# A change to a kernel

A Trainium2 kernel in raw Bass. Each change is traced through the code before it is run; then its result is given, and at the end why.

## The inputs

From the reference program:

~~~python
D_MODEL = 2048
BATCH = 1
SEQ = 256
DEPTH = 1
N_MIXERS = 4
HEAD_DIM = 128
N_HEADS = D_MODEL // HEAD_DIM
Q_BLOCK = 128
EPS = 1e-6
FOX_FGATE_BIAS = 2.0
MLA_Q_RANK = 512
MLA_KV_RANK = 512
MLA_NOPE = 128
MLA_ROPE = 64
MLA_V = 128
ROPE_THETA = 10000.0
SGU_CHUNK = 128
SGU_WIDTH = D_MODEL
SGU_GROUP_DIM = 128
SGU_GROUPS = SGU_WIDTH // SGU_GROUP_DIM
D_FF = 5632
CONV_WIDTH = 3
CHUNK = 64
HG_HEADS = 8
HG_DK = 128
HG_DV = 128
HG_WIDTH = HG_HEADS * HG_DV
AT_HEADS = 16
AT_DH = 64
AT_WIDTH = AT_HEADS * AT_DH
LEFT_CHUNKS = 8
BAND = (LEFT_CHUNKS + 1) * CHUNK
REL_CLIP = 256
N_REL = 2 * REL_CLIP + 1
D_FF_2 = 4 * D_MODEL
N_BRANCH = 2
D_IN = 4 * HG_WIDTH + 3 * AT_WIDTH + N_BRANCH * D_MODEL
SPLIT_POINTS = (HG_WIDTH, 2 * HG_WIDTH, 3 * HG_WIDTH, 4 * HG_WIDTH,
                4 * HG_WIDTH + AT_WIDTH, 4 * HG_WIDTH + 2 * AT_WIDTH, 4 * HG_WIDTH + 3 * AT_WIDTH)
_drawn_inputs = setup_inputs
def setup_inputs(seed=0):
    out = dict(first_inputs(seed))
    for name, value in second_inputs(seed + 1).items():
        if name != "x":
            out[name + "_2"] = value
    return out
def setup_inputs(seed=0):
    import zlib
    import numpy as np
    out = dict(_drawn_inputs(seed))
    spreads = {}
    factors = {'ffn_conv_b': 7.111,
     'hg_norm_w_2': 25.502,
     'rel_bias_2': 24.554,
     'norm_mix_w_2': 6.469,
     'norm_mlp_w_2': 16.437,
     'norm_final_w_2': 7.393}
    for name, (base, spread) in spreads.items():
        noise = np.random.default_rng([zlib.crc32(name.encode()), seed]).standard_normal(out[name].shape)
        drawn = base * np.exp(spread * noise) if base else spread * noise
        out[name] = __import__('jax').numpy.asarray(drawn.astype(out[name].dtype))
    for name, factor in factors.items():
        out[name] = (out[name] * factor).astype(out[name].dtype)
    return out
~~~

## The kernel

This version passes the check below. Parts that the changes do not touch are left out, as marked.

~~~python
from contextlib import ExitStack
import numpy as np
import concourse.bass as bass
from concourse import mybir
ALU = mybir.AluOpType
ACT = mybir.ActivationFunctionType
AX_X = mybir.AxisListType.X
F32 = mybir.dt.float32
F32R = mybir.dt.float32r
U8 = mybir.dt.uint8
P = 128
T = 256
TT = T // P
D = 2048
KT = D // P
EPS = 1e-6
BIG = 1e30
CW = 512
JT = CW // P
RING = 4
AHEAD = RING - 1
SLOT_K = 2
SPC = KT // SLOT_K
NCH = D // CW
FOX_H = 16
GROUPS = FOX_H // JT
D_FF = 5632
# ... lines 28 to 37 left out
C_ID, C_MIRROR, C_CAUSAL, C_BAND, C_SEL, C_AUG, C_END = 0, 128, 256, 512, 768, 784, 790
G_MIX, G_FFN, G_MIX2, G_MLP2, G_FQ, G_FK, G_LB, G_END = 0, 16, 32, 48, 64, 65, 66, 82
def constants():
# ... lines 41 to 48 left out
    rows = np.arange(P) // FOX_H
    for col, group, v in ((0, 0, 1), (1, 1, 1), (2, 2, 1), (2, 3, 1), (3, 2, 1), (4, 3, 1), (5, 0, -1), (5, 1, -1)):
# ... lines 51 to 61 left out
class Chain:
    def __init__(self, eng, sem):
        self.eng, self.sem, self.base, self.n = eng, sem, 0, 0
    def link(self, ins):
        ins.then_inc(self.sem, 1)
        self.n += 1
        self.eng.wait_ge(self.sem, self.base + self.n)
# ... lines 69 to 74 left out
def build_program(nc, a, out):
    with ExitStack() as ctx:
        def sb(name, shape, dt=F32):
            return ctx.enter_context(nc.sbuf_tensor(name, shape, dt))
        def sem(name):
            return ctx.enter_context(nc.semaphore(name))
        raw = sb("raw", [P, RING, SLOT_K * CW])
        w_hi = sb("w_hi", [P, RING, SLOT_K * CW], F32R)
        w_lo = sb("w_lo", [P, RING, SLOT_K * CW], F32R)
        A_hi, A_lo = sb("A_hi", [P, KT, T], F32R), sb("A_lo", [P, KT, T], F32R)
        B_hi, B_lo = sb("B_hi", [P, KT, T], F32R), sb("B_lo", [P, KT, T], F32R)
        C_hi, C_lo = sb("C_hi", [P, JT, T], F32R), sb("C_lo", [P, JT, T], F32R)
        resid = sb("resid", [P, TT, D])
        const = sb("const", [P, C_END])
        levels = sb("levels", [P, LEVELS, P], U8)
        gain = sb("gain", [P, G_END])
        conv = sb("conv", [P, 4, 2 * D_FF // P])
# ... lines 92 to 96 left out
        ident = const[:, C_ID:C_ID + P]
        def unit(k):
            return scratch[:, k, :]
# ... lines 100 to 105 left out
        fq_scale = small[:, 44:45]
# ... lines 107 to 111 left out
        lb_tmp = small[:, 74:98]
        f_bias = small[:, 98:114]
        mean_t = small[:, 130:138]
        wait_slot = small[:, 143:144]
        acc = ctx.enter_context(nc.psum_tensor("acc", [P, 8, CW], F32))
        BK = [(0, 1), (2, 3), (4, 5), (6, 7)]
        D1_BANKS = [BK[0], BK[1], BK[0], BK[3]]
        D2_BANKS, D2_LAST = [BK[1], BK[3], BK[0], BK[1]], [BK[0], BK[3], BK[1], BK[0]]
        turn_ps = acc[:, 4:6, :].rearrange("p b c -> p (b c)")
        pair3 = acc[:, 6:8, :].rearrange("p b c -> p (b c)")
        landed = [sem(f"landed{i}") for i in range(RING)]
# ... lines 123 to 128 stand in the diff
        product, gated_hi, squared, merge_read = sem("product"), sem("gated_hi"), sem("squared"), sem("merge_read")
        hg_gated = sem("hg_gated")
        out_sent, hg_gain_in, levels_made = sem("out_sent"), sem("hg_gain_in"), sem("levels_made")
        tabs_turned, tabs_kept, f_turned = sem("tabs_turned"), sem("tabs_kept"), sem("f_turned")
        f_hi, f_lo = sem("f_hi"), sem("f_lo")
        z1_half, z1_first = sem("z1_half"), sem("z1_first")
        turned, turn_act, turn_dve = sem("turned"), sem("turn_act"), sem("turn_dve")
        squares, sums, rstd_ready = sem("squares"), sem("sums"), sem("rstd_ready")
        z1_out, res1_out, up1_out, down1_out = sem("z1_out"), sem("res1_out"), sem("up1_out"), sem("down1_out")
        z2_out, merged_out, res2_out = sem("z2_out"), sem("merged_out"), sem("res2_out")
        up2_out, down2_out = sem("up2_out"), sem("down2_out")
        head_sums, head_rstd, head_normed = sem("head_sums"), sem("head_rstd"), sem("head_normed")
        f_log, log_f, cum_turned, cum_kept = (
            sem("f_log"), sem("log_f"), sem("cum_turned"), sem("cum_kept"))
        gates_row, qk_turned, qk_kept = sem("gates_row"), sem("qk_turned"), sem("qk_kept")
        scored, masked, exped, probs = sem("scored"), sem("masked"), sem("exped"), sem("probs")
        probs_turned, probs_kept, mixed = sem("probs_turned"), sem("probs_kept"), sem("mixed")
        mixed_hi, mixed_lo = sem("mixed_hi"), sem("mixed_lo")
        gate_sig, gated = sem("gate_sig"), sem("gated")
        zeroed, filled = sem("zeroed"), sem("filled")
        lv_ready, lv_done, lv_kept = sem("lv_ready"), sem("lv_done"), sem("lv_kept")
        hg_mixed, hg_square, hg_sums, hg_rstd, hg_normed = (
            sem("hg_mixed"), sem("hg_square"), sem("hg_sums"), sem("hg_rstd"), sem("hg_normed"))
        hg_sig, gate2_sig = sem("hg_sig"), sem("gate2_sig")
        final_ready, gained = [sem("final_ready0"), sem("final_ready1")], sem("gained")
        act_self, dve_self, pool_self = sem("act_self"), sem("dve_self"), sem("pool_self")
# ... lines 155 to 172 left out
        TN_X, TN_RES1, TN_FFN1, TN_DOWN1 = 0, 4, 8, 8 + 2 * FFN1
# ... lines 174 to 212 left out
                    if p == 2 * j + at[kind]]
        stage_q, stage_k = unit(0), unit(1)
        v_sb, sq_sb = unit(2), unit(3)
        qT, kT = unit(4)[:, 0:T], unit(4)[:, T:2 * T]
        cum_l, cum_t = unit(5)[:, 0:T], unit(5)[:, T:2 * T]
        logf = unit(5)[:, 2 * T:3 * T].rearrange("p (t c) -> p t c", t=TT)
        until = unit(5)[:, 3 * T:4 * T]
        fw_raw = unit(6)[:, 0:256]
        f_lin = unit(6)[0:FOX_H, 320:320 + T]
        f_logit, f_abs = unit(6)[:, 256:288], unit(6)[:, 288:320]
        fw_hi, fw_lo = (c[:, 0, :].rearrange("p (k n) -> p k n", k=KT) for c in (C_hi, C_lo))
# ... lines 224 to 229 stand in the diff
        q2T, k2T = unit(6)[:, 0:T], unit(6)[:, T:3 * T].rearrange("p (u t) -> p u t", u=2)
        h_q, h_k, run, rest = unit(4), unit(5), unit(6), unit(7)
        h_v, h_g = unit(8), unit(9)
        Z = [unit(10), unit(11)]
        near, far = unit(12), unit(13)[:, 0:CW]
        GATE_U = [8, 9, 10, 11, 12, 13, 14, 4]
        gain_out = scratch[:, 4:6, :].rearrange("p u c -> p (u c)")
        @block.sync
        def _(sp):
            x = a["x"].rearrange("b (t p) d -> p (b t) d", p=P)
            def load(R, p, w, row, col, wait=True):
                ring = p % RING
                if wait:
                    sp.wait_ge(w_lo_ready, RING * R + p - AHEAD)
                src = w[row:row + SLOT_K * P, bass.ds(col, CW)].rearrange("(k p) n -> p k n", p=P)
                sp.dma_start(raw[:, ring, :].rearrange("p (k n) -> p k n", k=SLOT_K), src).then_inc(landed[ring], 16)
            def fox_body(R, g, first=False):
# ... lines 247 to 256 stand in the diff
            for p, (c, k) in enumerate(OUT1):
                load(R2, p, a["wo1"], k * SLOT_K * P, c * CW)
            def ups1(R, i):
                for k in range(2):
                    for s in range(SPC):
                        load(R, k * SPC + s, a["up1"], s * SLOT_K * P, i * CW + k * D_FF)
            def downs(R, p0, w, i):
                for n in range(NCH):
                    for s in range(JT // SLOT_K):
                        rows = w[bass.ds(i * CW + s * SLOT_K * P, SLOT_K * P), n * CW:(n + 1) * CW]
                        p = p0 + n * (JT // SLOT_K) + s
                        sp.wait_ge(w_lo_ready, RING * R + p - AHEAD)
                        sp.dma_start(raw[:, p % RING, :].rearrange("p (k n) -> p k n", k=SLOT_K),
                                     rows.rearrange("(k p) n -> p k n", p=P)).then_inc(landed[p % RING], 16)
# ... lines 271 to 296 left out
            for k in range(2 * TT):
                t, v = k % 2, slice(k // 2 * D // 2, (k // 2 + 1) * D // 2)
                sp.wait_ge(final_ready[t], k // 2 + 1)
                sp.dma_start(o[:, t, v], resid[:, t, v]).then_inc(out_sent, 16)
            sp.wait_ge(out_sent, 2 * TT * 16)
        @block.tensor
        def _(pe):
            def gemm(R, p, hi, lo, kp, banks, first, last, late=None, half=None):
                pe.wait_ge(w_lo_ready, RING * R + p + 1)
                ring = p % RING
                for t in range(TT):
                    if late and t == 1:
                        pe.wait_ge(*late)
                    for kk in range(SLOT_K):
                        kt = kp * SLOT_K + kk
                        wh, wl = (w[:, ring, kk * CW:(kk + 1) * CW] for w in (w_hi, w_lo))
# ... lines 313 to 315 left out
                        m = pe.matmul(o, lo[:, kt, ts], wh, start=False, stop=last and kk == SLOT_K - 1)
                    if half and t == 0:
                        m.then_inc(half, 1)
                m.then_inc(slot_done, 1)
            def turn(src, n):
                pe.wait_ge(turn_act, n)
                pe.wait_ge(turn_dve, n)
                for j in range(JT):
                    for t in range(TT):
                        m = pe.transpose(turn_ps[:, j * T + t * P:j * T + (t + 1) * P], src(t, j), ident)
                m.then_inc(turned, 1)
            def halves(u):
# ... lines 328 to 347 stand in the diff
                    pe.wait_ge(f_lo, 1)
                    pe.wait_ge(tabs_kept, 1)
                    o = acc[0:FOX_H, 6, 0:T]
                    for kt in range(KT):
                        pe.matmul(o, fw_hi[:, kt, :], A_hi[:, kt, :], start=kt == 0, stop=False)
                        pe.matmul(o, fw_lo[:, kt, :], A_hi[:, kt, :], start=False, stop=False)
                        m = pe.matmul(o, fw_hi[:, kt, :], A_lo[:, kt, :], start=False, stop=kt == KT - 1)
                    m.then_inc(f_turned, 1)
                if p == 11:
                    pe.wait_ge(f_kept, 1)
                    for t in range(TT):
                        m = pe.transpose(acc[:, 6, T + t * FOX_H:T + (t + 1) * FOX_H], f_lin[:, t * P:(t + 1) * P],
# ... lines 360 to 363 left out
            def cumulate():
# ... lines 365 to 367 left out
                pe.matmul(acc[:, 7, P:T], logf[:, 1, :], until[:, 0:P], start=False, stop=True).then_inc(cum_turned, 1)
# ... lines 369 to 381 left out
            def fox_step(kind, g, j):
# ... lines 383 to 397 left out
                if kind == "mix":
# ... lines 399 to 403 left out
                    pe.matmul(acc[:, 5, P:T], v(1, j), pT[:, T:T + P], start=False, stop=True).then_inc(mixed, 1)
            def fox_pass(R, g, first=False):
                for p in range(3 * SPC):
                    if first:
                        first_steps(p)
                    else:
                        for kind, j in fox_steps(p):
                            fox_step(kind, g - 1, j)
                    c, s = divmod(p, SPC)
                    late = None
                    if s == 0 and c == 0 and not first:
                        pe.wait_ge(z1_first, 3 * g)
# ... lines 416 to 421 stand in the diff
            with pe.Fori(2, GROUPS) as g:
                fox_pass(R1 + F1 * g, g)
            for p, (c, k) in enumerate(OUT1):
                for kind, j in fox_steps(p, last=True):
                    fox_step(kind, GROUPS - 1, j)
                for m in range(NCH - 1):
                    if p == OUT1_END[m] + 2:
                        pe.wait_ge(res1_out, m + 1)
                        pe.wait_ge(mixed_lo, FOX_H)
                        turn(chunk_of_resid(m), TN_RES1 + m)
                late = None
# ... lines 433 to 438 left out
                if p == 0:
                    pe.wait_ge(mixed_lo, FOX_H - JT)
                if p == 12:
                    pe.wait_ge(mixed_lo, FOX_H)
                gemm(R2, p, B_hi, B_lo, k, BK[c % 2], k == 0, k == SPC - 1, late)
            def ups1(R, i, first=False):
                for p in range(2 * SPC):
                    c, s = divmod(p, SPC)
                    if first:
                        if p == 0:
                            pe.wait_ge(res1_out, 3)
                            pe.wait_ge(turn_dve, TN_RES1 + 3)
# ... lines 451 to 453 left out
                        if p == 6:
                            pe.wait_ge(turn_dve, TN_RES1 + 4)
# ... lines 456 to 492 left out
            def level(g, k):
# ... lines 494 to 498 left out
                elif k == 0:
                    pe.wait_ge(turn_dve, TN_HG + 3 * g + 2)
                    pe.wait_ge(turn_act, TN_HG + 3 * g + 2)
# ... lines 502 to 526 left out
            def at_step(kind, g, j):
                n = FOX_H + 8 * g + j
                pair = FOX_H + 4 * g + j // 2
                if kind == "turn_qk":
                    pe.wait_ge(z2_out, 8 + 6 * g + 2)
                    pe.wait_ge(qk_kept, pair)
                    pe.wait_ge(turn_dve, TN_HG + 6)
                    pe.wait_ge(turn_act, TN_HG + 6)
# ... lines 535 to 562 left out
            for p in range(Z2 * SPC):
# ... lines 564 to 583 left out
                if p == 0:
                    pe.wait_ge(down1_out, 4 * FFN1 - 1)
                    pe.wait_ge(turn_dve, TN_DOWN1 + 3)
                if p == 6:
                    pe.wait_ge(turn_dve, TN_DOWN1 + 4)
# ... lines 589 to 592 left out
            for p in range(NCH * SPC):
# ... lines 594 to 597 left out
                if p == 0:
                    pe.wait_ge(z2_out, Z2 - 1)
                    pe.wait_ge(turn_dve, TN_HG + 6)
                if p == H:
                    pe.wait_ge(z2_out, Z2)
                    pe.wait_ge(mixed_lo, FOX_H + AT_H // 2)
# ... lines 604 to 606 left out
            for p in range(NCH * SPC):
# ... lines 608 to 614 left out
                if p == 0:
                    pe.wait_ge(turn_dve, TN_MERGE + 3)
                if p == 6:
                    pe.wait_ge(turn_dve, TN_MERGE + 4)
# ... lines 619 to 624 left out
            def ups2(R, i, first=False):
                for p in range(SPC):
                    if first:
                        if p == 0:
                            pe.wait_ge(res2_out, 3)
                            pe.wait_ge(turn_dve, TN_RES2 + 3)
# ... lines 631 to 633 left out
                        if p == 6:
                            pe.wait_ge(turn_dve, TN_RES2 + 4)
# ... lines 636 to 656 left out
        def _(act):
            chain = Chain(act, act_self)
            def split(R, p):
                q = p + AHEAD
                act.wait_ge(landed[q % RING], 16 * (R + q // RING + 1))
                if not (isinstance(R, int) and R + q // RING == 0):
                    act.wait_ge(slot_done, RING * R + p)
                act.activation(w_hi[:, q % RING, :], raw[:, q % RING, :], ACT.Copy).then_inc(w_hi_ready, 1)
            def evacuate(dst, banks, scale, after, done, func=ACT.Copy, half=None, first=None):
                for t in range(TT):
                    if half and t == 0:
                        act.wait_ge(*half)
                    elif not half and t == 0 or half and t == 1:
                        act.wait_ge(slot_done, after)
# ... lines 671 to 673 left out
                m.then_inc(done, 1)
            def square(k, c):
                act.wait_ge(squares, NCH * k + c)
                for t in range(TT):
                    m = act.activation(junk[:, :], resid[:, t, c * CW:(c + 1) * CW], ACT.Square, scale=D ** -0.5,
                                       accum_out=ssq[:, t * NCH + c:t * NCH + c + 1])
                    if t < TT - 1:
                        chain.link(m)
                m.then_inc(squares, 1)
            def operand(n, hi, kt, g=None):
                act.wait_ge(turned, n + 1)
                if g is None:
                    m = act.activation(hi[:, kt:kt + JT, :].rearrange("p k t -> p (k t)"), turn_ps, ACT.Copy)
                else:
                    for j in range(JT):
                        m = act.activation(hi[:, kt + j, :], turn_ps[:, j * T:(j + 1) * T], ACT.Copy,
                                           scale=gain[:, g + kt + j:g + kt + j + 1])
                m.then_inc(turn_act, 1)
            def softmax(n, buf):
                act.wait_ge(masked, n + 1)
                for t in range(TT):
                    v = prob[:, buf, t * P:t * P + (t + 1) * P]
                    m = act.activation(v, v, ACT.Exp, scale=-1.0, bias=least[:, 2 * buf + t:2 * buf + t + 1],
                                       accum_out=psums[:, 2 * buf + t:2 * buf + t + 1])
                m.then_inc(exped, 1)
            def keep_probs(n):
                act.wait_ge(probs_turned, n + 1)
                act.wait_ge(mixed, n)
                act.activation(pT[:, :], acc[:, 7, 0:3 * P], ACT.Copy).then_inc(probs_kept, 1)
            def keep_mix(n, nth, dst):
# ... lines 704 to 736 stand in the diff
                    act.wait_ge(rstd_ready, 1)
                if p == 8:
                    act.wait_ge(lb_shift, 1)
                    act.activation(lb_tmp[:, 0:16], lb_tmp[:, 0:16], ACT.Exp).then_inc(lb_exp, 1)
                if p == 9:
                    act.wait_ge(f_turned, 1)
                    act.activation(f_lin, acc[0:FOX_H, 6, 0:T], ACT.Copy).then_inc(f_kept, 1)
                if p == 12:
                    act.wait_ge(f_z, 1)
                    chain.link(act.activation(f_abs, f_logit, ACT.Abs))
# ... lines 747 to 752 stand in the diff
                    act.dma_start(hg_gain[:, :], a["hg_gain"].partition_broadcast(P)).then_inc(hg_gain_in, 16)
            def fox_step(kind, g, j):
                n = JT * g + j
                if kind == "turn_qk":
                    act.wait_ge(qk_turned, n + 1)
                    act.wait_ge(scored, n)
                    act.activation(qT, acc[:, 4, 0:T], ACT.Copy, scale=fq_scale)
                    act.activation(kT, acc[:, 4, T:2 * T], ACT.Copy, scale=gain[:, G_FK:G_FK + 1]).then_inc(qk_kept, 1)
                if kind == "score":
                    softmax(n, j % 2)
                if kind == "turn_p":
# ... lines 764 to 792 left out
            def conv_tap(i, half, dst, n):
                act.wait_ge(turned, n + 1)
                for j in range(JT):
                    col = JT * i + j + half * (D_FF // P)
                    m = act.activation(dst[:, j * T:(j + 1) * T], turn_ps[:, j * T:(j + 1) * T], ACT.Identity,
                                       scale=conv[:, 2, bass.ds(col, 1)], bias=conv[:, 3, bass.ds(col, 1)])
                m.then_inc(turn_act, 1)
            def conv_value(i):
                conv_tap(i, 1, u_T, TN_FFN1 + 2 * i + 1)
            def gated_value(i, hi=C_hi):
                act.wait_ge(product, i + 1)
                act.activation(hi[:, 0:JT, :].rearrange("p k t -> p (k t)"), u_T, ACT.Copy).then_inc(gated_hi, 1)
            def ups1(R, i, first=False):
                for p in range(2 * SPC):
# ... lines 807 to 811 left out
                    if not first and p == 1:
                        act.wait_ge(slot_done, RING * R)
# ... lines 814 to 816 left out
                    if p == 10:
# ... lines 818 to 820 left out
                        act.wait_ge(turn_dve, TN_FFN1 + 2 * i + 1)
                        act.activation(s_T, g_T, ACT.Sigmoid).then_inc(gate_sig, 1)
                    if p % SPC == SPC - 1:
                        if not (first and p < SPC):
                            act.wait_ge(turned, TN_FFN1 + 2 * i + p // SPC)
# ... lines 826 to 846 left out
            def keep_z2(c):
                after = RING * R4 + SPC * (c + 1)
                banks = BK[c % 2]
                if c < 8:
                    g, k = divmod(c, 4)
                    if k == 0 and g:
                        act.wait_ge(turned, TN_HG + 1)
                    if k == 1 and g:
                        act.wait_ge(turned, TN_HG + 2)
# ... lines 856 to 860 left out
                    if k == 3:
                        act.wait_ge(turn_dve, TN_HG + 3 * g + 2)
                        act.wait_ge(z2_out, c + 1)
                        act.activation(unit(14), h_g, ACT.Sigmoid).then_inc(hg_sig, 1)
                elif 8 <= c < 11 or 14 <= c < 17:
                    g, k = divmod(c - 8, 6)
                    if k < 2:
                        act.wait_ge(*((qk_turned, FOX_H + 4) if g else (turned, TN_HG + 5)))
                        evacuate((stage_q, stage_k)[k], banks, rstd, after, z2_out)
                    else:
                        act.wait_ge(slot_done, after)
                        act.wait_ge(*((mixed, FOX_H + 8) if g else (zeroed, 1)))
# ... lines 873 to 878 left out
                else:
                    if c == 11:
                        act.wait_ge(turned, TN_HG + 6)
                        act.wait_ge(hg_normed, 2)
                    if c == 21:
                        act.wait_ge(scored, FOX_H + AT_H)
# ... lines 885 to 903 left out
            for p in range(Z2 * SPC):
# ... lines 905 to 910 left out
                if step:
                    g, kind, k = step
                    if kind in ("turn_q", "turn_f"):
                        f = kind == "turn_f"
                        act.wait_ge(turned, TN_HG + 3 * g + f + 1)
                        act.wait_ge(turn_dve, TN_HG + 3 * g + f)
# ... lines 917 to 919 left out
                        act.activation(unit(14), turn_ps, ACT.Sigmoid).then_inc(turn_act, 1)
                    if kind == "mix":
                        act.wait_ge(hg_mixed, g + 1)
                        act.wait_ge(hg_gated, g + 1)
                        act.activation(unit(14), pair3, ACT.Square, scale=P ** -0.5).then_inc(hg_square, 1)
# ... lines 925 to 949 left out
            def ups2(R, i, first=False):
                for p in range(SPC):
# ... lines 952 to 956 left out
                    if not first and p == 2:
                        act.wait_ge(slot_done, RING * R)
                        operand(TN_FFN2 + i - 1, C_hi, 0)
                if not first:
                    act.wait_ge(turned, TN_FFN2 + i)
# ... lines 962 to 981 left out
            for k in range(2):
                v = resid[:, 1, k * D // 2:(k + 1) * D // 2]
                act.activation(v, v, ACT.Copy, scale=rstd[:, 1:2]).then_inc(final_ready[1], 1)
        @block.vector
        def _(dve):
            chain = Chain(dve, dve_self)
            f32 = lambda ap: ap.bitcast(F32)
            def split(R, p):
                q = p + AHEAD
                dve.wait_ge(w_hi_ready, RING * R + q + 1)
                dve.tensor_tensor(w_lo[:, q % RING, :], raw[:, q % RING, :], f32(w_hi[:, q % RING, :]),
                                  ALU.subtract).then_inc(w_lo_ready, 1)
            def operand(n, hi, lo, kt, g=None):
                dve.wait_ge(turn_act, n + 1)
                if g is None:
                    m = dve.tensor_tensor(flat(lo[:, kt:kt + JT, :]), turn_ps, f32(flat(hi[:, kt:kt + JT, :])), ALU.subtract)
                else:
                    for j in range(JT):
                        m = dve.scalar_tensor_tensor(
                            out=lo[:, kt + j, :], in0=turn_ps[:, j * T:(j + 1) * T],
                            scalar=gain[:, g + kt + j:g + kt + j + 1], in1=f32(hi[:, kt + j, :]),
                            op0=ALU.mult, op1=ALU.subtract)
                m.then_inc(turn_dve, 1)
            def flat(v):
                return v.rearrange("p k t -> p (k t)")
            def sum_squares(k):
                dve.wait_ge(squares, NCH * (k + 1))
                dve.tensor_reduce(ssum, ssq.rearrange("p (t c) -> p t c", t=TT), AX_X, ALU.add).then_inc(sums, 1)
            def add_chunk(c, banks, after, done):
                dve.wait_ge(slot_done, after)
                v = resid[:, :, c * CW:(c + 1) * CW]
                dve.tensor_tensor(v, v, acc[:, banks[0]:banks[1] + 1, :], ALU.add).then_inc(done, 1)
            def heads_of(u):
                return u.rearrange("p (h d) -> p h d", d=P)
            def mask_scores(n, buf, mask):
                dve.wait_ge(scored, n + 1)
                dve.memset(wait_slot, 0.0)
                for t in range(TT):
                    v = slice(t * P, t * P + (t + 1) * P)
                    m = dve.tensor_tensor_reduce(
                        out=prob[:, buf, v], in0=acc[:, 6, v], in1=const[:, mask + (1 - t) * P:mask + 2 * P],
                        scale=1.0, scalar=3e38, op0=ALU.add, op1=ALU.min,
                        accum_out=least[:, 2 * buf + t:2 * buf + t + 1])
                m.then_inc(masked, 1)
                dve.wait_ge(exped, n + 1)
                chain.link(dve.reciprocal(precip[:, 2 * buf:2 * buf + 2], psums[:, 2 * buf:2 * buf + 2]))
                for t in range(TT):
                    v = prob[:, buf, t * P:t * P + (t + 1) * P]
                    m = dve.tensor_scalar(v, v, precip[:, 2 * buf + t:2 * buf + t + 1], None, ALU.mult)
                m.then_inc(probs, 1)
# ... lines 1032 to 1055 stand in the diff
                if p == 9:
                    dve.wait_ge(lb_exp, 1)
                    chain.link(dve.tensor_tensor(lb_tmp[:, 16:24], lb_tmp[:, 0:8], lb_tmp[:, 8:16], ALU.add))
                    chain.link(dve.reciprocal(lb_tmp[:, 16:24], lb_tmp[:, 16:24]))
                    chain.link(dve.tensor_tensor(lbnd, lb_tmp[:, 0:8], lb_tmp[:, 16:24], ALU.mult))
                    chain.link(dve.tensor_scalar(one_lb, lbnd, -1.0, 1.0, ALU.mult, ALU.add))
                if p == 11:
                    dve.wait_ge(f_in, 32)
                    dve.wait_ge(f_turned, 2)
                    dve.wait_ge(rstd_ready, 1)
                    for t in range(TT):
                        v = slice(t * FOX_H, (t + 1) * FOX_H)
                        m = dve.scalar_tensor_tensor(out=f_logit[:, v], in0=acc[:, 6, T:T + TT * FOX_H][:, v],
                                                     scalar=rstd[:, t:t + 1], in1=f_bias, op0=ALU.mult, op1=ALU.add)
                    m.then_inc(f_z, 1)
                if p == 13:
                    dve.wait_ge(f_log, 1)
                    for k in range(4):
                        m = dve.scalar_tensor_tensor(out=logf[:, :, k * FOX_H:(k + 1) * FOX_H],
                                                     in0=f_logit.rearrange("p (t h) -> p t h", t=TT), scalar=0.0,
                                                     in1=f_abs.rearrange("p (t h) -> p t h", t=TT),
# ... lines 1077 to 1082 stand in the diff
                    for k, v in enumerate((cum_l, cum_r)):
                        c = C_AUG + 3 * k
                        chain.link(dve.tensor_scalar(cum_t, f32(cum_hi), const[:, c:c + 1], const[:, c + 2:c + 3],
                                                     ALU.mult, ALU.add))
                        m = dve.scalar_tensor_tensor(out=v, in0=f32(cum_lo), scalar=const[:, c + 1:c + 2], in1=cum_t,
                                                     op0=ALU.mult, op1=ALU.add)
                        if k == 0:
                            chain.link(m)
                    m.then_inc(cum_kept, 1)
            def head_squares(u, nth):
                dve.wait_ge(z1_out, nth)
                chain.link(dve.scalar_tensor_tensor(out=sq_sb, in0=u, scalar=1.0 / P, in1=u,
                                                    op0=ALU.mult, op1=ALU.mult))
                dve.tensor_reduce(head_ss, heads_of(sq_sb), AX_X, ALU.add).then_inc(head_sums, 1)
            def head_norm(u, nth):
                dve.wait_ge(head_rstd, nth)
                dve.tensor_tensor(heads_of(u), heads_of(u), head_rs.unsqueeze(2).to_broadcast([P, 2 * JT, P]),
                                  ALU.mult).then_inc(head_normed, 1)
# ... lines 1101 to 1138 left out
            def conv_taps(i, half, dst, n):
                dve.wait_ge(turn_act, n + 1)
                for d in (1, 2):
                    for j in range(JT):
                        col = JT * i + j + half * (D_FF // P)
# ... lines 1144 to 1149 left out
                m.then_inc(turn_dve, 1)
            def value_steps(step, i, hi=C_hi, lo=C_lo):
# ... lines 1152 to 1155 left out
                if step == 2:
                    dve.wait_ge(gated_hi, i + 1)
                    dve.tensor_tensor(flat(lo[:, 0:JT, :]), u_T, f32(flat(hi[:, 0:JT, :])), ALU.subtract).then_inc(gated, 1)
            def gated_product(i):
                dve.wait_ge(turn_dve, TN_FFN1 + 2 * i + 2)
                dve.tensor_tensor(u_T, u_T, g_T, ALU.mult).then_inc(product, 1)
# ... lines 1162 to 1197 left out
            def make_level(g, k):
                h = 1 << (k - 1)
                z = blocks_of(Z[k % 2], h)
                q, kk, r, e = (blocks_of(u, h) for u in (h_q, h_k, run, rest))
# ... lines 1202 to 1204 left out
                dve.tensor_tensor(z[:, :, 1, :], q[:, :, 1, :], r[:, :, 1, :], ALU.mult).then_inc(lv_ready, 1)
# ... lines 1206 to 1211 left out
            def keep_level(g, k):
# ... lines 1213 to 1219 left out
                if k == LEVELS:
                    dve.tensor_copy(far, o[:, 0:CW]).then_inc(lv_kept, 1)
# ... lines 1222 to 1224 left out
            for p in range(Z2 * SPC):
                split(R4, p)
                if p == 1:
# ... lines 1228 to 1231 left out
                    dve.wait_ge(filled, 5)
                step = hg_step(p)
                if step:
                    g, kind, k = step
                    if kind == "turn_q":
                        dve.wait_ge(turn_act, TN_HG + 3 * g + 1)
                        if g:
                            dve.wait_ge(lv_done, LEVELS + 1)
                        dve.scalar_tensor_tensor(out=h_q, in0=turn_ps, scalar=float(P) ** -0.5, in1=unit(14),
                                                 op0=ALU.mult, op1=ALU.mult).then_inc(turn_dve, 1)
                    if kind == "turn_f":
                        dve.wait_ge(turn_act, TN_HG + 3 * g + 2)
# ... lines 1244 to 1249 left out
                        dve.tensor_scalar(h_k, run, -1.0, 1.0, ALU.mult, ALU.add).then_inc(turn_dve, 1)
# ... lines 1251 to 1257 left out
                    if kind == "mix":
                        dve.wait_ge(hg_square, g + 1)
                        dve.tensor_reduce(head_ss, heads_of(unit(14)), AX_X, ALU.add).then_inc(hg_sums, 1)
                for g, b in enumerate(HG_AT):
                    if p == b + 32:
# ... lines 1263 to 1266 left out
                        dve.tensor_tensor(Z[0], Z[0], h_g, ALU.mult).then_inc(hg_normed, 1)
                    if p == b + 34:
                        operand(TN_HG + 3 * g + 2, B_hi, B_lo, g * JT)
                    if p == 4 * SPC * (g + 1):
                        dve.wait_ge(hg_sig, g + 1)
                        chain.link(dve.tensor_tensor(h_g, h_g, unit(14), ALU.mult))
                        dve.tensor_tensor(heads_of(h_g), heads_of(h_g),
                                          hg_gain[:, :].unsqueeze(1).to_broadcast([P, 2 * JT, P]),
                                          ALU.mult).then_inc(hg_gated, 1)
# ... lines 1276 to 1282 left out
            for p in range(NCH * SPC):
# ... lines 1284 to 1287 left out
                if s % H == H - 1:
                    k = s // H
                    dve.wait_ge(gate2_sig, n + 1)
                    dve.wait_ge(slot_done, RING * R5 + p + 1)
                    if k == 0 and n:
                        dve.wait_ge(turned, TN_MERGE + n)
                    g3 = unit(GATE_U[n + NCH * k]).rearrange("p (t c) -> p t c", t=TT)
                    dve.tensor_tensor((stage_q, stage_k)[k].rearrange("p (t c) -> p t c", t=TT), g3,
                                      acc[:, 2 * k:2 * k + 2, :], ALU.mult).then_inc(merge_read, 1)
# ... lines 1297 to 1308 left out
            def ups2(R, i, first=False):
# ... lines 1310 to 1317 left out
                dve.tensor_tensor(stage_q, stage_q, stage_q, ALU.mult).then_inc(squared, 1)
# ... lines 1319 to 1326 left out
            def gain_chunk(c):
                dve.wait_ge(squares, NCH * 4 + c + 1)
                v = slice(c * CW, (c + 1) * CW)
                dve.tensor_tensor(resid[:, :, v], resid[:, :, v], gain_out[:, v].unsqueeze(1).to_broadcast([P, TT, CW]),
                                  ALU.mult).then_inc(gained, 1)
# ... lines 1332 to 1339 left out
            for k in range(2):
                v = resid[:, 0, k * D // 2:(k + 1) * D // 2]
                dve.tensor_scalar(v, v, rstd[:, 0:1], None, ALU.mult).then_inc(final_ready[0], 1)
        @block.gpsimd
        def _(pool):
            chain = Chain(pool, pool_self)
            pool.memset(nothalf, -0.5).then_inc(filled, 1)
            pool.memset(eps, EPS).then_inc(filled, 1)
# ... lines 1348 to 1408 left out
def kernel(**inputs):
# ... lines 1410 to 1413 left out
    const, until, levels = constants()
# ... lines 1415 to 1425 left out
        "rows": np.concatenate([gains, taps, row_tiles("ffn_conv_b", 88)]),
# ... lines 1427 to 1438 left out
~~~

## The check

Each version is built for the chip and then run in the instruction-level simulator with its race detector on. The run must end, and the outputs must be finite and agree with the reference within bounds. A version can fail by a data race, a semaphore race, a deadlock, NaN or inf, wrong values, a read of memory that it has not written, or a refusal by the build. The simulator fills memory that was never written with NaN and refuses most reads of bytes that still belong to an earlier tile.

## Change 1, to the kernel above

~~~diff
--- before.py
+++ after.py
@@ -123,6 +123,9 @@
         w_hi_ready, w_lo_ready, slot_done = sem("w_hi_ready"), sem("w_lo_ready"), sem("slot_done")
         x_in = [sem(f"x_in{c}") for c in range(NCH)]
         ident_in, const_in, tab_in, f_kept = sem("ident_in"), sem("const_in"), sem("tab_in"), sem("f_kept")
+        x_early, w_early, mix_in, mix_turned = sem("x_early"), sem("w_early"), sem("mix_in"), sem("mix_turned")
+        early_turned, early_hi, early_lo = sem("early_turned"), sem("early_hi"), sem("early_lo")
+        w0_hi, w0_lo = sem("w0_hi"), sem("w0_lo")
         f_in, late_in, level_in, gain_in = sem("f_in"), sem("late_in"), sem("level_in"), sem("gain_in")
         bias_in = [sem("bias_in0"), sem("bias_in1")]
         lb_shift, lb_exp, f_z = sem("lb_shift"), sem("lb_exp"), sem("f_z")
@@ -224,6 +227,7 @@
         row_l, cum_r, cum_hi, cum_lo = C_hi[:, 1:3, :], C_hi[:, 3, :], C_lo[:, 1, :], C_lo[:, 2, :]
         prob = unit(7)[:, 0:768].rearrange("p (b c) -> p b c", b=2)
         tabs = unit(8)[:, 0:5 * P].rearrange("p (k c) -> p k c", k=5)
+        mix_rows = unit(8)[0:KT, 5 * P:6 * P]
         g_T, u_T, s_T = unit(1), unit(2), unit(3)
         v_pad = scratch[:, 2:4, :].rearrange("p t (h d) -> p t h d", d=P)
         bias_T = scratch[:, 4:6, :].rearrange("p u c -> p (u c)").rearrange("p (h t) -> p h t", t=T)
@@ -247,10 +251,21 @@
                 for k in range(3):
                     for s in range(SPC):
                         p = k * SPC + s
+                        if first and p == 0:
+                            first_loads()
+                            continue
                         if first and p < NCH:
+                            load(R, p, a["w1"], s * SLOT_K * P, g * CW + k * D, wait=False)
                             c = slice(p * CW, (p + 1) * CW)
                             sp.dma_start(resid[:, :, c], x[:, :, c]).then_inc(x_in[p], 16)
-                        load(R, p, a["w1"], s * SLOT_K * P, g * CW + k * D, wait=not (first and p < RING))
+                            continue
+                        load(R, p, a["w1"], s * SLOT_K * P, g * CW + k * D)
+            def first_loads():
+                h = CW // 2
+                sp.dma_start(resid[:, :, 0:h], x[:, :, 0:h]).then_inc(x_early, 16)
+                sp.dma_start(raw[:, 0, 0:CW], a["w1"][0:P, 0:CW]).then_inc(w_early, 16)
+                sp.dma_start(raw[:, 0, CW:2 * CW], a["w1"][P:2 * P, 0:CW]).then_inc(landed[0], 16)
+                sp.dma_start(resid[:, :, h:CW], x[:, :, h:CW]).then_inc(x_in[0], 16)
             fox_body(R1, 0, first=True)
             with sp.Fori(1, GROUPS) as g:
                 fox_body(R1 + F1 * g, g)
@@ -328,20 +343,49 @@
                 return lambda t, j: u[:, t * CW + j * P:t * CW + (j + 1) * P]
             def chunk_of_resid(c):
                 return lambda t, j: resid[:, t, c * CW + j * P:c * CW + (j + 1) * P]
+            def turn_pair(j0, done):
+                for j in (j0, j0 + 1):
+                    for t in range(TT):
+                        m = pe.transpose(acc[:, 4 + j, t * P:(t + 1) * P], chunk_of_resid(0)(t, j), ident)
+                m.then_inc(done, 1)
+            def turn_tabs():
+                pe.wait_ge(tab_in, 16)
+                for k, (rows, col) in enumerate([(G_END, 0)] + [(88, P * (1 + k)) for k in range(4)]):
+                    m = pe.transpose(acc[:, 6 + k // 4, (col % CW):(col % CW) + rows], tabs[0:rows, k, :],
+                                     ident[0:rows, 0:rows])
+                m.then_inc(tabs_turned, 1)
+            def gemm_first():
+                for kk in range(SLOT_K):
+                    pe.wait_ge(early_hi, kk + 1)
+                    pe.wait_ge((w0_hi, w_hi_ready)[kk], 1)
+                    wh, wl = (w[:, 0, kk * CW:(kk + 1) * CW] for w in (w_hi, w_lo))
+                    for t in range(TT):
+                        pe.matmul(acc[:, BK[0][t], :], A_hi[:, kk, t * P:(t + 1) * P], wh, start=kk == 0, stop=False)
+                    pe.wait_ge(early_lo, kk + 1)
+                    for t in range(TT):
+                        pe.matmul(acc[:, BK[0][t], :], A_lo[:, kk, t * P:(t + 1) * P], wh, start=False, stop=False)
+                    pe.wait_ge((w0_lo, w_lo_ready)[kk], 1)
+                    for t in range(TT):
+                        m = pe.matmul(acc[:, BK[0][t], :], A_hi[:, kk, t * P:(t + 1) * P], wl, start=False, stop=False)
+                m.then_inc(slot_done, 1)
             pe.wait_ge(ident_in, 16)
-            pe.wait_ge(tab_in, 16)
-            for k, (rows, col) in enumerate([(G_END, 0)] + [(88, P * (1 + k)) for k in range(4)]):
-                m = pe.transpose(acc[:, 6 + k // 4, (col % CW):(col % CW) + rows], tabs[0:rows, k, :],
-                                 ident[0:rows, 0:rows])
-            m.then_inc(tabs_turned, 1)
+            pe.wait_ge(mix_in, 16)
+            pe.transpose(acc[:, 3, 0:KT], mix_rows, ident[0:KT, 0:KT]).then_inc(mix_turned, 1)
             def first_steps(p):
                 if p == 0:
+                    pe.wait_ge(x_early, 16)
+                    turn_pair(0, early_turned)
                     pe.wait_ge(x_in[0], 16)
-                    turn(chunk_of_resid(0), TN_X)
-                if p < 6 and p % 2 == 0:
-                    c = p // 2 + 1
-                    pe.wait_ge(x_in[c], 16)
-                    turn(chunk_of_resid(c), TN_X + c)
+                    turn_pair(2, turned)
+                if p == 1:
+                    pe.wait_ge(turn_dve, TN_X + 1)
+                if p in (1, 2, 3):
+                    pe.wait_ge(x_in[p], 16)
+                    turn(chunk_of_resid(p), TN_X + p)
+                if p in (2, 4):
+                    pe.wait_ge(turn_dve, TN_X + 1 + p // 2)
+                if p == 4:
+                    turn_tabs()
                 if p == 6:
                     pe.wait_ge(turn_dve, NCH)
                 if p == 9:
@@ -416,6 +460,9 @@
                         late = z1_out, 3 * g
                     if s == 0 and c == 2:
                         pe.wait_ge(z1_out, 3 * g + 1)
+                    if first and p == 0:
+                        gemm_first()
+                        continue
                     gemm(R, p, A_hi, A_lo, s, BK[c % 2], s == 0, s == SPC - 1, late, z1_half if s == SPC - 1 else None)
             fox_pass(R1, 0, first=True)
             fox_pass(R1 + F1, 1)
@@ -704,33 +751,49 @@
                 act.wait_ge(mixed, n + 1)
                 act.activation(dst, acc[:, 5, 0:T].unsqueeze(1), ACT.Copy).then_inc(mixed_hi, 1)
             act.dma_start(ident, a["const"][:, C_ID:C_ID + P]).then_inc(ident_in, 16)
+            act.dma_start(mix_rows, a["rows"][0:KT, :]).then_inc(mix_in, 16)
+            act.wait_ge(mix_turned, 1)
+            chain.link(act.activation(gain[:, G_MIX:G_MIX + KT], acc[:, 3, 0:KT], ACT.Copy))
+            def early_operand(j):
+                return act.activation(A_hi[:, j, :], acc[:, 4 + j, 0:T], ACT.Copy,
+                                      scale=gain[:, G_MIX + j:G_MIX + j + 1])
+            def early_split(kk):
+                v = slice(kk * CW, (kk + 1) * CW)
+                return act.activation(w_hi[:, 0, v], raw[:, 0, v], ACT.Copy)
+            act.wait_ge(early_turned, 1)
+            early_operand(0).then_inc(early_hi, 1)
+            act.wait_ge(w_early, 16)
+            early_split(0).then_inc(w0_hi, 1)
+            early_operand(1).then_inc(early_hi, 1)
+            act.wait_ge(landed[0], 16)
+            early_split(1).then_inc(w_hi_ready, 1)
             act.dma_start(tabs[0:88, :, :], a["rows"].rearrange("(k r) c -> r k c", k=5)).then_inc(tab_in, 16)
-            act.dma_start(fw_raw.rearrange("p (k n) -> p k n", k=KT),
-                          a["w1"][:, 3 * D:3 * D + FOX_H].rearrange("(k p) n -> p k n", p=P)).then_inc(f_in, 16)
-            act.dma_start(f_bias, a["b_f"].partition_broadcast(P)).then_inc(f_in, 16)
-            act.dma_start(const[:, P:C_END], a["const"][:, P:C_END]).then_inc(const_in, 16)
-            act.wait_ge(tabs_turned, 1)
-            act.activation(gain[:, :], acc[:, 6, 0:G_END], ACT.Copy)
-            act.activation(conv[:, 0:3, :], acc[:, 6, P:4 * P].rearrange("p (k c) -> p k c", k=3)[:, :, 0:88], ACT.Copy)
-            chain.link(act.activation(conv[:, 3, :], acc[:, 7, 0:88], ACT.Copy))
-            act.activation(fq_scale, gain[:, G_FQ:G_FQ + 1], ACT.Copy, scale=-float(P) ** -0.5).then_inc(tabs_kept, 1)
-            split(0, -AHEAD)
-            operand(TN_X, A_hi, 0, G_MIX)
+            act.wait_ge(turned, 1)
+            early_operand(2).then_inc(early_hi, 1)
+            early_operand(3).then_inc(turn_act, 1)
             split(0, 1 - AHEAD)
             operand(TN_X + 1, A_hi, JT, G_MIX)
             split(0, 2 - AHEAD)
+            operand(TN_X + 2, A_hi, 2 * JT, G_MIX)
+            def keep_tabs():
+                act.wait_ge(tabs_turned, 1)
+                act.activation(gain[:, KT:G_END], acc[:, 6, KT:G_END], ACT.Copy)
+                act.activation(conv[:, 0:3, :], acc[:, 6, P:4 * P].rearrange("p (k c) -> p k c", k=3)[:, :, 0:88], ACT.Copy)
+                chain.link(act.activation(conv[:, 3, :], acc[:, 7, 0:88], ACT.Copy))
+                act.activation(fq_scale, gain[:, G_FQ:G_FQ + 1], ACT.Copy, scale=-float(P) ** -0.5).then_inc(tabs_kept, 1)
             def first_steps(p):
-                if p in (1, 3):
-                    c = 2 + p // 2
-                    operand(TN_X + c, A_hi, c * JT, G_MIX)
+                if p == 0:
+                    operand(TN_X + 3, A_hi, 3 * JT, G_MIX)
+                if p == 1:
+                    act.wait_ge(filled, 5)
+                if 1 <= p <= 4:
+                    square(0, p - 1)
                 if p == 2:
-                    act.wait_ge(filled, 5)
-                    square(0, 0)
+                    act.dma_start(f_bias, a["b_f"].partition_broadcast(P)).then_inc(f_in, 16)
+                    act.dma_start(fw_raw.rearrange("p (k n) -> p k n", k=KT),
+                                  a["w1"][:, 3 * D:3 * D + FOX_H].rearrange("(k p) n -> p k n", p=P)).then_inc(f_in, 16)
                 if p == 4:
-                    square(0, 1)
-                if p == 5:
-                    square(0, 2)
-                    square(0, 3)
+                    keep_tabs()
                 if p == 6:
                     act.wait_ge(f_in, 32)
                     act.activation(fw_hi[:, :, :].rearrange("p k n -> p (k n)"), fw_raw, ACT.Copy).then_inc(f_hi, 1)
@@ -747,6 +810,7 @@
                     chain.link(act.activation(f_abs, f_abs, ACT.Exp, scale=-1.0))
                     act.activation(f_abs, f_abs, ACT.Ln, bias=1.0).then_inc(f_log, 1)
                 if p == 7:
+                    act.dma_start(const[:, P:C_END], a["const"][:, P:C_END]).then_inc(const_in, 16)
                     act.dma_start(until, a["until"]).then_inc(late_in, 16)
                 if p == 14:
                     act.dma_start(unit(9), a["levels"]).then_inc(level_in, 16)
@@ -1032,24 +1096,37 @@
             def keep_mix(nth, hi, lo):
                 dve.wait_ge(mixed_hi, nth + 1)
                 dve.tensor_tensor(lo, acc[:, 5, 0:T].unsqueeze(1), f32(hi), ALU.subtract).then_inc(mixed_lo, 1)
-            split(0, -AHEAD)
-            operand(TN_X, A_hi, A_lo, 0, G_MIX)
+            def early_operand(j):
+                dve.wait_ge(*((early_hi, j + 1) if j < 3 else (turn_act, 1)))
+                return dve.scalar_tensor_tensor(
+                    out=A_lo[:, j, :], in0=acc[:, 4 + j, 0:T], scalar=gain[:, G_MIX + j:G_MIX + j + 1],
+                    in1=f32(A_hi[:, j, :]), op0=ALU.mult, op1=ALU.subtract)
+            def early_split(kk):
+                v = slice(kk * CW, (kk + 1) * CW)
+                dve.wait_ge((w0_hi, w_hi_ready)[kk], 1)
+                return dve.tensor_tensor(w_lo[:, 0, v], raw[:, 0, v], f32(w_hi[:, 0, v]), ALU.subtract)
+            early_operand(0).then_inc(early_lo, 1)
+            early_split(0).then_inc(w0_lo, 1)
+            early_operand(1).then_inc(early_lo, 1)
+            early_split(1).then_inc(w_lo_ready, 1)
+            early_operand(2)
+            early_operand(3).then_inc(turn_dve, 1)
             split(0, 1 - AHEAD)
             operand(TN_X + 1, A_hi, A_lo, JT, G_MIX)
             split(0, 2 - AHEAD)
+            operand(TN_X + 2, A_hi, A_lo, 2 * JT, G_MIX)
             def first_steps(p):
-                if p in (1, 3):
-                    c = 2 + p // 2
-                    operand(TN_X + c, A_hi, A_lo, c * JT, G_MIX)
+                if p == 0:
+                    operand(TN_X + 3, A_hi, A_lo, 3 * JT, G_MIX)
                 if p == 5:
                     sum_squares(0)
                 if p == 6:
-                    dve.wait_ge(const_in, 16)
                     dve.wait_ge(f_hi, 1)
                     dve.tensor_tensor(flat(fw_lo[:, :, :]), fw_raw, f32(flat(fw_hi[:, :, :])),
                                       ALU.subtract).then_inc(f_lo, 1)
                 lb0, lb1 = gain[:, G_LB:G_LB + HG_H], gain[:, G_LB + HG_H:G_LB + 2 * HG_H]
                 if p == 7:
+                    dve.wait_ge(tabs_kept, 1)
                     chain.link(dve.tensor_tensor(lb_tmp[:, 16:24], lb0, lb1, ALU.max))
                     dve.tensor_tensor(lb_tmp[:, 0:8], lb0, lb_tmp[:, 16:24], ALU.subtract)
                     dve.tensor_tensor(lb_tmp[:, 8:16], lb1, lb_tmp[:, 16:24], ALU.subtract).then_inc(lb_shift, 1)
@@ -1077,6 +1154,7 @@
                                                      op0=ALU.min, op1=ALU.subtract)
                     m.then_inc(log_f, 1)
                 if p == 2 * SPC:
+                    dve.wait_ge(const_in, 16)
                     dve.wait_ge(cum_turned, 1)
                     chain.link(dve.tensor_copy(cum_hi, acc[:, 7, 0:T]))
                     chain.link(dve.tensor_tensor(cum_lo, acc[:, 7, 0:T], f32(cum_hi), ALU.subtract))
~~~

### Trace

1. The hunks, in the diff's order.
 - Nine new semaphores: x_early, w_early, mix_in, mix_turned, early_turned, early_hi, early_lo, w0_hi, w0_lo.
 - New view mix_rows, unit(8)[0:16, 640:768].
 - SP: weight slot 0 and x chunk 0 each load in two DMAs. Loads 1 to 3 go ahead of their x chunk.
 - PE: mix gains are turned into bank 3, chunk 0 into banks 4 to 7. gemm_first replaces gemm for p=0. Chunk turns move to p=1,2,3, turn_tabs to p=4 (banks 6, 7).
 - ACT: early gain copy, early operands and splits. keep_tabs at p=4, squares at p=1 to 4, f_in DMAs at p=2, const DMA at p=7.
 - DVE: matching early operands and splits. The const_in wait moves from p=6 to p=16, and a tabs_kept wait appears at p=7.

2. mix_rows: who writes it before PE reads it? ACT issues `act.dma_start(mix_rows, a["rows"][0:KT, :])` with mix_in +16, and PE waits `mix_in, 16` and `ident_in, 16` first. tabs holds columns 0:640 of unit(8), mix_rows 640:768, and a unit is 1024 wide, so they are disjoint. The tabs DMA reads rows as "(k r) c" with k=0 holding gains, so rows 0:16 are gains 0:16, and G_MIX is 0. The transpose of [16,128] with ident[0:16,0:16] gives [128,16] in bank 3. ACT waits mix_turned, copies to gain[:, 0:16], and chain.link waits for completion before any scale operand is read.

3. Could PE overwrite bank 3 while ACT reads it? BK[1] is first written at p=8, after gemm_first has waited early_hi, which ACT raises after the linked copy. That closes it.

4. Early turns. turn_pair(0) waits x_early; j=0,1 need resid columns 0:256, and h=256. turn_pair(2) waits x_in[0], covering 256:512. Operand j reads only bank 4+j. ACT reads bank 4+j first, and DVE reads it after `early_hi, j+1` (j<3) or `turn_act, 1` (j=3), by which time ACT is on another bank. PE writes 6 and 7 while ACT or DVE is on 4 and 5. The Trainium skill's PSUM page makes two engines in one bank and quadrant at once an error; no pair meets here.

5. Is the reuse of banks 4 and 5 by turn(1) safe? At p=1 PE waits `turn_dve, TN_X + 1` = 1, and turn waits turn_act ≥ 1. turn_dve 1 comes from DVE operand 3, behind operands 0 to 2 on that queue, which the PSUM page calls strict FIFO. ACT's reads of these banks already precede DVE's through early_hi. Ordered.

6. Semaphore counts for chunk turns. turned: 1 from turn_pair(2), then 2, 3, 4 at p=1, 2, 3. operand(n) waits turned ≥ n+1, so operands 1, 2, 3 match 2, 3, 4. turn_act and turn_dve rise likewise to 4, the NCH that PE awaits at p=6. All increments of each come from one engine.

7. Does gemm read a chunk before its halves exist? p=1 uses kt 2,3: turn_dve ≥ 1. p=2 and 3 use kt 4 to 7: `1 + p // 2` = 2 at p=2. p=4 and 5 use kt 8 to 11: 3 at p=4. p=6 and 7 use kt 12 to 15: 4. Each is covered.

8. gemm_first, kk=0: early_hi 1 and w0_hi 1, then hi by w_hi into banks 0 and 1 with start=True. early_lo 1, then lo by w_hi. w0_lo 1, then hi by w_lo. kk=1: early_hi 2, w_hi_ready 1, early_lo 2, w_lo_ready 1, start=False. Each bank gets one start, three products per kt, and one slot_done. p=1 follows with first false. The group stays whole.

9. Ring slot 0. raw[:,0,0:512] is guarded by w_early and the other half by landed[0] = 16. w_hi_ready and w_lo_ready rise once for the slot, so split(0,-2) waits w_hi_ready 2 correctly. Load 4 waits w_lo_ready ≥ 1, raised by DVE's second half after both ACT reads (w0_hi, w_hi_ready) and the first DVE half. It raises landed[0] to 32, as split(0,1) expects. split(0,1) rewrites w_hi slot 0 only after slot_done 1. DMA halves never share a counter with another DMA in flight.

10. Is there a cycle? ACT needs mix_turned, early_turned, w_early, landed[0] and turned 1, all before gemm_first on PE or from SP. DVE follows ACT. gemm_first needs only early results 0 and 1 of both. ACT's operand(1) then waits turned 2, which PE issues at p=1 after turn_dve 1. operand(2) needs turned 3, after gemm 1 (w_lo_ready 2, split before operand(1)). operand(3) at first_steps(0) needs turned 4, after gemm 2 (w_lo_ready 3, split before operand(2)). gemm 3 needs w_lo_ready 4 from split(0,0), but turn(3) precedes gemm 3, so either order of split and first_steps in the hidden loop works. No cycle appears.

11. turn_tabs at p=4: banks 6 and 7 were last read by operands 2 and 3, behind turn_dve 1. tab_in is issued by ACT well before. keep_tabs waits tabs_turned; PE reaches it needing only w_lo_ready 4 and turn_dve 3. The f matmul into bank 6 at p=9 still waits tabs_kept. keep_tabs writes gain 16:82, while DVE's operand 3 may still read gain 12:16: no overlap. DVE's lb0, lb1 (66:82) now sit behind the new `tabs_kept, 1`. conv and fq_scale readers come later, past PE's tabs_kept wait and ACT's f_turned wait.

12. Squares at p=1 to 4: ACT has waited turned 4 at p=0, and PE had waited every x DMA by then, so resid is complete. filled 5 precedes at p=1. sum_squares waits 4. junk's definition is left out; its form shows no alias.

13. Moved DMAs. f_in reaches 32 from two DMAs, and both waiters want 32. const columns 128: now load at p=7, and the printed DVE reader, C_AUG at p=16, follows the moved wait. Could another engine read const earlier? Masks belong to scores in later passes, ordered behind cum_kept and hence DVE's wait. cumulate's printed matmul uses logf and until; its other lines and the pool code are left out.

14. New operands: ACT reads PSUM with a [P,1] scale, and DVE takes one PSUM input plus SBUF. Both forms are already in operand. With nine more semaphores the kernel stays below the 256 on the core, of which some are reserved.

15. Forecast: no fault is met on any printed path. The riskiest new access is turn(1) rewriting banks 4 and 5, closed by `pe.wait_ge(turn_dve, TN_X + 1)`; next is the late const load, closed by the moved const_in wait. A small remainder lies in the hidden users of const and junk.

Verdict before the run: it passes the check (chance of passing: 85 in 100).

### Result

The version passed the check. It also gave the right result on a Trainium2 chip.

## Why change 1 passed

A near version failed with a data race:

~~~text
PsumBankConflict: PSUM bank conflict (core 0): DVE READ(acc) and the earlier Activation READ(acc) both use PSUM bank 4, partitions 0-31, and nothing orders them: the earlier instruction is Activation instruction #6 and engine DVE is only synchronized with Activation instructions through #4.
Prior Instruction I-8922 : ACT Activation out=[dt.float32r@A_hi_set+256:[[4096, 128], [1, 256]]] in=[dt.float32@acc_set+2304:[[4096, 128], [1, 256]], 0, dt.float32@gain_set+1:[[82, 128], [1, 1]], 0] func=ActivationFunctionType.Copy  update:S[early_hi]++1
[cut]
~~~

From that version to this one:

~~~diff
--- before.py
+++ after.py
@@ -347,5 +347,5 @@
                 for j in (j0, j0 + 1):
                     for t in range(TT):
-                        m = pe.transpose(turn_ps[:, j * T + t * P:j * T + (t + 1) * P], chunk_of_resid(0)(t, j), ident)
+                        m = pe.transpose(acc[:, 4 + j, t * P:(t + 1) * P], chunk_of_resid(0)(t, j), ident)
                 m.then_inc(done, 1)
             def turn_tabs():
@@ -371,5 +371,5 @@
             pe.wait_ge(ident_in, 16)
             pe.wait_ge(mix_in, 16)
-            pe.transpose(acc[:, 7, P:P + KT], mix_rows, ident[0:KT, 0:KT]).then_inc(mix_turned, 1)
+            pe.transpose(acc[:, 3, 0:KT], mix_rows, ident[0:KT, 0:KT]).then_inc(mix_turned, 1)
             def first_steps(p):
                 if p == 0:
@@ -754,7 +754,7 @@
             act.dma_start(mix_rows, a["rows"][0:KT, :]).then_inc(mix_in, 16)
             act.wait_ge(mix_turned, 1)
-            chain.link(act.activation(gain[:, G_MIX:G_MIX + KT], acc[:, 7, P:P + KT], ACT.Copy))
+            chain.link(act.activation(gain[:, G_MIX:G_MIX + KT], acc[:, 3, 0:KT], ACT.Copy))
             def early_operand(j):
-                return act.activation(A_hi[:, j, :], turn_ps[:, j * T:(j + 1) * T], ACT.Copy,
+                return act.activation(A_hi[:, j, :], acc[:, 4 + j, 0:T], ACT.Copy,
                                       scale=gain[:, G_MIX + j:G_MIX + j + 1])
             def early_split(kk):
@@ -1100,5 +1100,5 @@
                 dve.wait_ge(*((early_hi, j + 1) if j < 3 else (turn_act, 1)))
                 return dve.scalar_tensor_tensor(
-                    out=A_lo[:, j, :], in0=turn_ps[:, j * T:(j + 1) * T], scalar=gain[:, G_MIX + j:G_MIX + j + 1],
+                    out=A_lo[:, j, :], in0=acc[:, 4 + j, 0:T], scalar=gain[:, G_MIX + j:G_MIX + j + 1],
                     in1=f32(A_hi[:, j, :]), op0=ALU.mult, op1=ALU.subtract)
             def early_split(kk):
~~~

The easiest place to break was chunk 0's early turn, where ACT and DVE follow each other one 256-column piece (one j) at a time. ACT makes `early_operand(1)` while DVE, released by `early_hi` at 1, may still be on `early_operand(0)`.

`pe.transpose(acc[:, 4 + j, t * P:(t + 1) * P], ...)` keeps this right: each j has its own bank, 4 to 7. DVE enters a bank only after ACT's increment for that j, and ACT is by then on another.

The near version packed by `turn_ps[:, j * T + t * P:...]`, so j=0 and j=1 shared bank 4. The message names ACT's read at acc+2304, which is 4·512+256: bank 4, j=1, updating `early_hi`. The DVE partner is likely `early_operand(0)`. Disjoint columns do not help. The message and the Trainium skill's PSUM page agree that two engines on one bank and quadrant conflict, two reads included.

With j=3 now in bank 7, the mix gains moved from bank 7 to bank 3. `turn_pair(2, turned)` waits only `x_in[0]`, so leaving them there would likely have set a PE write against ACT's gain copy (not run).

Reuse of banks 4 and 5 by `turn` at p=1 is held by `pe.wait_ge(turn_dve, TN_X + 1)`, which `turn`'s own wait on `turn_dve` repeats. No chip run of the near version is shown.

The trace in hindsight. Step 4 decided it: it gave each j its own bank and found ACT already on another bank when DVE enters, which is the property the near version lacked. Step 3 covered the gains in bank 3, and step 5 the reuse of banks 4 and 5. 

Steps 12 and 13 rested on left-out lines, for `junk` and for hidden readers of `const`. The result settles both for the checker, and the chip run gave the right output. Step 10 likewise left the order of split and `first_steps` open; no deadlock was met.

To carry over. When a change splits a PSUM handoff so that two engines follow each other piece by piece, check that the pieces lie in different banks, not merely in different columns, and that whatever used the newly taken banks has moved or is ordered.
